# A change to a kernel

A Trainium2 kernel in Tile. Each change is traced through the code before it is run; then its result is given, and at the end why.

## The inputs

From the reference program:

~~~python
D_MODEL = 1024
BATCH = 1
SEQ = 256
DEPTH = 1
CHUNK = 64
RET_HEADS = 4
RET_HEAD_DIM = D_MODEL // 8
RET_WIDTH = RET_HEADS * RET_HEAD_DIM
POOL_WINDOWS = (2, 4, 8, 16)
POOL_GROUPS = len(POOL_WINDOWS)
POOL_GROUP_DIM = D_MODEL // 8
POOL_WIDTH = POOL_GROUPS * POOL_GROUP_DIM
MIX_WIDTH = RET_WIDTH + POOL_WIDTH
IN_WIDTH = 4 * RET_WIDTH + POOL_WIDTH
D_FF = ((8 * D_MODEL // 3 + 127) // 128) * 128
CONV_WIDTH = 3
ROPE_BASE = 10000.0
LN_EPS = 1e-5
RMS_EPS = 1e-6
DEEPNORM_ALPHA = (2.0 * DEPTH) ** 0.25
DEEPNORM_BETA = (8.0 * DEPTH) ** -0.25
Q_BLOCK = 128
HG_HEADS = 8
HG_DK = 128
HG_DV = D_MODEL // HG_HEADS
HG_KW = HG_HEADS * HG_DK
HG_VW = HG_HEADS * HG_DV
FOX_HEADS = 8
FOX_DH = 128
FOX_W = FOX_HEADS * FOX_DH
MEM_LEN = 256
MEM_HEADS = 4
MEM_DH = D_MODEL // MEM_HEADS
D_FF_2 = 2816
N_BRANCH = 2
EPS = 1e-6
IN_SPLITS = [HG_KW, HG_KW, HG_VW, HG_VW, FOX_W, FOX_W, FOX_W, FOX_HEADS, N_BRANCH * D_MODEL]
IN_COLS = sum(IN_SPLITS)
def setup_inputs(seed=0):
    out = dict(first_inputs(seed))
    for name, value in second_inputs(seed + 1).items():
        if name != "x":
            out[name + "_2"] = value
    return out
def setup_inputs(seed=0):
    import zlib
    import numpy as np
    out = dict(_drawn_inputs(seed))
    spreads = {}
    factors = {'conv_b': 8.0, 'b_gate_2': 8.0, 'ffn2_pre_g_2': 3.106, 'ffn2_post_g_2': 4.236}
    for name, (base, spread) in spreads.items():
        noise = np.random.default_rng([zlib.crc32(name.encode()), seed]).standard_normal(out[name].shape)
        drawn = base * np.exp(spread * noise) if base else spread * noise
        out[name] = __import__('jax').numpy.asarray(drawn.astype(out[name].dtype))
    for name, factor in factors.items():
        out[name] = (out[name] * factor).astype(out[name].dtype)
    return out
~~~

## The kernel

This version passes the check below. Parts that the changes do not touch are left out, as marked.

~~~python
from contextlib import ExitStack
import concourse.bass as bass
import concourse.tile as tile
from concourse import mybir
from concourse._compat import with_exitstack
F32 = mybir.dt.float32
F32R = mybir.dt.float32r
U8 = mybir.dt.uint8
AF = mybir.ActivationFunctionType
ALU = mybir.AluOpType
MULT, ADD, SUB, MIN, MAX = ALU.mult, ALU.add, ALU.subtract, ALU.min, ALU.max
D = 1024
T = 256
KD = 8
NFF = 22
LN_EPS = 1e-5
RMS_EPS = 1e-6
ALPHA = 2.0 ** 0.25
RING = 6
RAW = 6
SLOTS = 54
COLS = [
    ("pool_scale", 4), ("ln1_g", 8), ("ln1_b", 8), ("conv_w0", 22), ("conv_w1", 22), ("conv_w2", 22),
    ("conv_b", 22), ("ln2_g", 8), ("ln2_b", 8), ("f1_pre", 8), ("f1_post", 8), ("mix_pre", 8),
    ("lb0", 8), ("lb1", 8), ("hg_g", 8), ("b_gate", 16), ("mix_post", 8), ("mem_pre", 8),
    ("mem_kv", 8), ("mem_post", 8), ("f2_pre", 8), ("f2_post", 8), ("fox_b", 1),
]
COL = {}
_n = 0
for _name, _w in COLS:
    COL[_name] = _n
    _n += _w
NCOL = _n
TAB = [("fmask", 256), ("ident", 128), ("sel", 8)]
TAB1 = [("ropeC", 256), ("ropeS", 256), ("dt", 1024), ("win", 1536)]
TOFF = {}
_n = 0
for _name, _w in TAB:
    TOFF[_name] = (_n, _w)
    _n += _w
NTAB = _n
for _name, _w in TAB1:
# ... lines 43 to 45 left out
LEVELS = (0, 1, 2, 4, 8, 16)
MOFF = [0, 128, 192, 256, 320, 384, 448]
FILL1, FILL2, FILL3, FILL4 = ["k"] * 4, ["k"] * 4, ["v"] * 2, ["v"] * 2
def make_plan():
    plan = []
    cnt = {}
    def add(name, n=1):
        for _ in range(n):
            plan.append((name, cnt.setdefault(name, 0)))
            cnt[name] += 1
    def fill(kinds):
        for k in kinds:
            add("mk") if k == "k" else add("mv", 2)
# ... lines 59 to 81 left out
    add("brb", 8)
    add("gt", 8)
    add("ga", 8)
    add("bra", 8)
    add("wo2", 8)
    fill(FILL4)
    add("mq", 8)
    add("mo", 8)
    for _ in range(NFF):
        add("gate2"), add("up2")
    add("down2", NFF)
    return plan
PLAN = make_plan()
NP = len(PLAN)
class Stream:
    def __init__(self, nc, w, raw_p, ring_p):
        self.nc, self.w, self.raw_p, self.ring_p = nc, w, raw_p, ring_p
        self.raw = {}
        self.parts = {}
        self.n_dma = self.n_hi = self.n_split = self.n_take = self.n_done = 0
    def _dma(self):
        t = self.raw_p.tile([128, 1024], F32, tag="raw", name="raw")
        self.nc.sync.dma_start(out=t, in_=self.w[self.n_dma])
        self.raw[self.n_dma] = t
        self.n_dma += 1
    def _hi(self):
        self.prefetch()
        hi = self.ring_p.tile([128, 1024], F32R, tag="hi", name="whi")
        self.nc.scalar.copy(out=hi, in_=self.raw[self.n_hi])
        self.parts[self.n_hi] = hi
        self.n_hi += 1
    def _lo(self):
        i = self.n_split
        if self.n_hi <= i:
            self._hi()
        lo = self.ring_p.tile([128, 1024], F32R, tag="lo", name="wlo")
        self.nc.vector.tensor_sub(out=lo, in0=self.raw.pop(i), in1=self.parts[i])
        self.parts[i] = (self.parts[i], lo)
        self.n_split += 1
        self.prefetch()
    def prefetch(self):
        while self.n_dma < min(NP, self.n_split + RAW):
            self._dma()
    def take(self, name):
        i = self.n_take
        assert PLAN[i][0] == name, (i, PLAN[i], name)
        while self.n_split <= i:
            self._lo()
        self.n_take += 1
        return self.parts[i]
    def done(self, n=1):
        for _ in range(n):
            del self.parts[self.n_done]
            self.n_done += 1
    def pump(self, lag=1, most=None):
        if most is None:
            most = 1 if self.n_hi - self.n_take >= RING - 2 else 2
        while most and self.n_hi < min(NP, self.n_done - lag + RING):
            self._hi()
            most -= 1
        self.flush(1)
    def flush(self, keep=0):
        while self.n_split < self.n_hi - keep:
            self._lo()
@with_exitstack
def tile_model(ctx: ExitStack, tc: tile.TileContext, w, xT, memT, memt, cols, tabs, masks, wpool, wfb, outT):
    nc = tc.nc
    PE, ACT, DVE = nc.tensor, nc.scalar, nc.vector
    const = ctx.enter_context(tc.tile_pool(name="const", bufs=1))
    raw_p = ctx.enter_context(tc.tile_pool(name="raw", bufs=RAW))
    ring_p = ctx.enter_context(tc.tile_pool(name="ring", bufs=RING))
    act_p = ctx.enter_context(tc.tile_pool(name="act", bufs=SLOTS))
    t1_p = ctx.enter_context(tc.tile_pool(name="t1", bufs=10))
    sm_p = ctx.enter_context(tc.tile_pool(name="sm", bufs=8))
    acc_p = ctx.enter_context(tc.tile_pool(name="acc", bufs=5, space=bass.MemoryType.PSUM))
    att_p = ctx.enter_context(tc.tile_pool(name="att", bufs=2, space=bass.MemoryType.PSUM))
    st_p = ctx.enter_context(tc.tile_pool(name="st", bufs=1, space=bass.MemoryType.PSUM))
    ctx.enter_context(tc.manual_schedule())
    def slot(name, dt=F32, shape=(128, 2, 256)):
        return act_p.tile(list(shape), dt, tag="u2", name=name)
    def t1(name="t1", dt=F32):
        return t1_p.tile([128, 256], dt, tag="t1", name=name)
    def small(name, n=2):
        return sm_p.tile([128, n], F32, tag="sm", name=name)
    def acc():
        return acc_p.tile([128, 512], F32, tag="acc", name="acc")
    def att():
        return att_p.tile([128, 512], F32, tag="att", name="att")
    class Act:
        def __init__(self, name, n, dt=F32, lazy=True):
            self.name, self.dt, self.t = name, dt, [None] * ((n + 1) // 2)
        def __getitem__(self, k):
            if self.t[k // 2] is None:
                self.t[k // 2] = slot(f"{self.name}{k // 2}", self.dt)
            return self.t[k // 2][:, k % 2, :]
        def pair(self, k):
            self[2 * k]
            return self.t[k]
    class HL:
        def __init__(self, name, n):
            self.h, self.l = Act(name + "h", n, F32R), Act(name + "l", n, F32R)
        def __getitem__(self, k):
            return self.h[k], self.l[k]
    c_sb = const.tile([128, NCOL], F32, name="c_sb")
    tab = const.tile([128, NTAB], F32, name="tab")
    mk_sb = const.tile([128, MOFF[-1]], U8, name="mk_sb")
# ... lines 188 to 191 left out
    wfb_sb = const.tile([128, 64], F32, name="wfb_sb")
    ones = const.tile([128, 1], F32, name="ones")
    eps = const.tile([128, 4], F32, name="eps")
    dummy = const.tile([128, 1], F32, name="dummy")
    sel = const.tile([40, 8], F32R, name="sel")
    onerow = const.tile([8, 256], F32, name="onerow")
    lb = const.tile([128, 2, 8], F32, name="lb")
    a_buf = [const.tile([128, 3, 2, 128], F32, name=f"a_buf{i}") for i in range(2)]
    def col(name, i):
        return c_sb[:, COL[name] + i:COL[name] + i + 1]
    def tb(name):
        a, n = TOFF[name]
        return tab[:, a:a + n]
    ident = tb("ident")
    EPS_LN, EPS_RMS, EPS_HALF = eps[:, 0:1], eps[:, 1:2], eps[:, 2:3]
    ws = Stream(nc, w, raw_p, ring_p)
    def mm3(out, wp, ws_, xp, start, stop):
        wh, wl = ws_(wp[0]), ws_(wp[1])
        PE.matmul(out=out, lhsT=wh, rhs=xp[0], start=start, stop=False)
        PE.matmul(out=out, lhsT=wh, rhs=xp[1], start=False, stop=False)
        PE.matmul(out=out, lhsT=wl, rhs=xp[0], start=False, stop=stop)
    def mm3i(out, xp, xs, wp, ws_, start, stop):
        xh, xl = xs(xp[0]), xs(xp[1])
        wh, wl = ws_(wp[0]), ws_(wp[1])
        PE.matmul(out=out, lhsT=xh, rhs=wh, start=start, stop=False)
        PE.matmul(out=out, lhsT=xh, rhs=wl, start=False, stop=False)
        PE.matmul(out=out, lhsT=xl, rhs=wh, start=False, stop=stop)
    def ksl(k):
        return lambda t: t[:, k * 128:(k + 1) * 128]
    def tok(a):
        return slice(a * 128, (a + 1) * 128)
    def project(name, hl, ps=None):
        wp = ws.take(name)
        ps = ps if ps is not None else acc()[:, 0:256]
        for k in range(KD):
            mm3(ps, wp, ksl(k), hl[k], k == 0, k == KD - 1)
        ws.done()
        return ps
    def project_i(name, hl, before_k=None, after=None):
        ps = [acc(), acc()]
        for p in range(4):
            if before_k:
                before_k(2 * p)
                before_k(2 * p + 1)
            wp = ws.take(name)
            for kk in range(2):
# ... lines 238 to 242 left out
            if after:
                after()
            elif not before_k and p < 3:
                step()
        return ps
    def wave(names, hl, before_k=None, order=range(KD), K=KD):
        wps = [ws.take(n) for n in names]
        pss = [acc() for _ in names]
        order = list(order)
        for j, k in enumerate(order):
            if before_k:
                before_k(k)
            for wp, ps in zip(wps, pss):
                mm3(ps[:, 0:256], wp, ksl(k), hl[k], j == 0, j == K - 1)
        ws.done(len(names))
        return [ps[:, 0:256] for ps in pss]
    bg, bg2 = [], []
    def run_bg(q):
        if q:
            g = q.pop(0)
            try:
                next(g)
                q.insert(min(len(q), 1), g)
            except StopIteration:
                pass
    def tick(n=1):
        for q in (bg, bg2):
            for _ in range(n):
                run_bg(q)
    def step(n=1):
        ws.pump()
        tick(n)
    def drain_bg():
        while bg or bg2:
            tick()
    def tok_sum(st, c, parts):
        for a in range(2):
            for j, p in enumerate(parts):
                PE.matmul(out=st[:, c + a:c + a + 1], lhsT=p[:, tok(a)], rhs=ones, start=j == 0,
                          stop=j == len(parts) - 1)
    def bcast(out, v):
        for a in range(2):
            PE.matmul(out=out[:, tok(a)], lhsT=v[:, a:a + 1].to_broadcast([128, 128]), rhs=ident, start=True,
                      stop=True)
    def rstd_tok(st, c, scale, eps_ap, name, n=2):
        r = small(name, n)
        ACT.activation(out=r, in_=st[:, c:c + n], func=AF.Sqrt, scale=scale, bias=eps_ap)
        DVE.reciprocal(out=r, in_=r)
        return r
    class Presum:
        def __init__(self, n, name):
            self.s, self.first, self.pend, self.name = None, None, None, name
        def add(self, a):
            if self.first is None:
                self.first = a
                return
            if self.pend is not None:
                if self.s is None:
                    self.s = t1(self.name)
                    DVE.tensor_add(out=self.s, in0=self.first, in1=self.pend)
                else:
                    DVE.tensor_add(out=self.s, in0=self.s, in1=self.pend)
            self.pend = a
        def parts(self):
            return [self.s, self.pend]
    behind = []
    def catch_up():
        while behind:
            behind.pop(0)()
    def hilo(hl, k, src):
        ACT.copy(out=hl.h[k], in_=src)
        behind.append(lambda: DVE.tensor_sub(out=hl.l[k], in0=src, in1=hl.h[k]))
    def chain(a, b, per):
        ws.flush()
        a(0)
        for k in range(KD):
            if k + 1 < KD:
                a(k + 1)
            b(k)
            ws.flush()
            fill(per)
        fill_rest()
        fill_late()
    memhl = HL("mem", 8)
    mem_k = Act("mk", 8)
    mem_v = [[slot(f"mv{g}", shape=(128, 512)) for g in range(2)] for _ in range(0)]
    mem_vt = {}
    memR = {}
    filler = {"g": None}
    nmk = [0]
    nmv = [0]
    def fill_gen(kinds):
        late = None
        for kind in kinds:
            ps = att()
            if kind == "k":
                f = nmk[0]
                nmk[0] += 1
                wp = ws.take("mk")
                for k in range(KD):
                    mm3(ps[:, 0:256], wp, ksl(k), memhl[k], k == 0, k == KD - 1)
                    if k == 5 and late:
                        late()
                    if k < KD - 1:
                        yield
                ws.done()
                def late(ps=ps, f=f):
                    DVE.tensor_mul(out=mem_k[f], in0=ps[:, 0:256], in1=memR["bc"])
                    ws.pump()
            else:
                c = nmv[0]
                nmv[0] += 1
                wps = [ws.take("mv"), ws.take("mv")]
                mem_vt[c] = slot(f"mv{c}")
                for a in range(2):
                    for k in range(KD):
                        mm3i(ps[:, a * 256:(a + 1) * 256], memhl[k], lambda t: t[:, tok(a)], wps[k // 4],
                             lambda t: t[:, (k % 4) * 256:(k % 4 + 1) * 256], k == 0, k == KD - 1)
                        if a == 0 and k == 5 and late:
                            late()
                        if a == 0 or k < KD - 1:
                            yield
                ws.done(2)
                def late(ps=ps, vt=mem_vt[c]):
                    for b in range(2):
                        ACT.mul(vt[:, b, :], ps[:, b * 256:(b + 1) * 256], memR["tok"][:, b:b + 1])
                    ws.pump(1, 2)
            yield
        filler["late"] = late
    def fill_late():
        f = filler.pop("late", None)
        if f:
            f()
    def fill_start(kinds):
        filler["g"] = fill_gen(kinds)
    def fill(n):
        g = filler["g"]
        while g is not None and n:
            try:
                next(g)
            except StopIteration:
                filler["g"] = g = None
            n -= 1
    def fill_rest():
        fill(10 ** 6)
    x = Act("x", 8)
    for j in range(4):
        nc.scalar.dma_start(out=x.pair(j), in_=xT[:, j * 512:(j + 1) * 512])
    ws.prefetch()
    nc.gpsimd.dma_start(out=c_sb, in_=cols)
    nc.gpsimd.dma_start(out=rope_sb, in_=tabs[:, NTAB:NTAB + 512])
    for i in range(2):
        nc.gpsimd.dma_start(out=dt_sb[i], in_=tabs[:, NTAB + 512 * (i + 1):NTAB + 512 * (i + 2)])
    for i in range(3):
        nc.gpsimd.dma_start(out=win_sb[i], in_=tabs[:, NTAB + 512 * (i + 3):NTAB + 512 * (i + 4)])
    nc.gpsimd.dma_start(out=tab, in_=tabs[:, 0:NTAB])
# ... lines 399 to 405 left out
    for i in range(2):
        nc.gpsimd.memset(a_buf[i], 0.0)
    def preload(func):
        ACT.activation(out=dummy, in_=ones, func=func)
    warm = const.tile([128, 512], F32R, name="warm")
    DVE.memset(warm.bitcast(F32), 0.0)
# ... lines 412 to 415 left out
    def x_parts(k):
        if k % 2 == 0:
            j = k // 2
            ACT.copy(out=hl.h.pair(j), in_=x.pair(j))
            DVE.tensor_sub(out=hl.l.pair(j), in0=x.pair(j), in1=hl.h.pair(j))
    def after_p():
        ws.pump()
    pps = project_i("p", hl, before_k=x_parts, after=after_p)
    p_sb = [slot(f"p{a}", shape=(128, 512)) for a in range(2)]
    for a in range(2):
        ACT.copy(out=p_sb[a], in_=pps[a])
    ws.pump()
    vps = project_i("v", hl)
    v_sb = [slot(f"v{a}", shape=(128, 512)) for a in range(2)]
    for a in range(2):
        ACT.copy(out=v_sb[a], in_=vps[a])
    ws.pump()
    mixin = HL("mix", 8)
    ret = Act("ret", 4)
# ... lines 435 to 437 left out
    def rope(ps, out):
        sw = slot("sw")
        for p0, p1 in ((0, 64), (64, 0)):
            ACT.copy(out=sw[p0:p0 + 64], in_=ps[p1:p1 + 64])
        cs, sn = (rope_sb[:, i:i + 1, :].to_broadcast([128, 2, 256]) for i in range(2))
        DVE.tensor_mul(out=out, in0=ps, in1=cs)
        DVE.tensor_mul(out=sw, in0=sw, in1=sn)
        DVE.tensor_add(out=out, in0=out, in1=sw)
    def retention(h, qk):
# ... lines 447 to 451 left out
        DVE.tensor_mul(out=s[:, 0:256], in0=sc[:, 0:256], in1=dt)
        DVE.tensor_mul(out=s[:, 256:384], in0=sc[:, 256:384], in1=dt[:, 0:128])
# ... lines 454 to 457 left out
        PE.matmul(out=o[:, 128:256], lhsT=v_sb[1][:, hs], rhs=s[:, 256:384], start=False, stop=True)
        ACT.copy(out=ret[h], in_=o[:, 0:256])
        sq = t1("rsq")
        ACT.square(out=sq, in_=o[:, 0:256])
        yield
        st = st_p.tile([128, 512], F32, tag="st", name="st")
# ... lines 464 to 466 left out
        st = st_p.tile([128, 512], F32, tag="st", name="st")
        bcast(st[:, 256:512], r)
        DVE.tensor_mul(out=ret[h], in0=ret[h], in1=st[:, 256:512])
# ... lines 470 to 478 left out
    nc.gpsimd.tensor_copy(out=mk_sb, in_=mkf[:, 0:MOFF[-1]])
    nc.gpsimd.dma_start(out=wfb_sb, in_=wfb)
    def mem_prep():
        ss = small("mss", 4)
        for k in range(8):
            g = col("mem_kv", k)
            ACT.mul(memhl.h[k], mem_in[k], g)
            if k % 2:
                j = k // 2
                ACT.activation(out=mem_tok[j], in_=mem_tok[j], func=AF.Square, accum_out=ss[:, j:j + 1])
                yield
            DVE.scalar_tensor_tensor(out=memhl.l[k], in0=mem_in[k], scalar=g, in1=memhl.h[k], op0=MULT, op1=SUB)
        r = const.tile([128, 2], F32, name="memRt")
        DVE.tensor_add(out=r, in0=ss[:, 0:4:2], in1=ss[:, 1:4:2])
        ACT.activation(out=r, in_=r, func=AF.Sqrt, scale=1.0 / D, bias=EPS_RMS)
        DVE.reciprocal(out=r, in_=r)
        yield
        st = st_p.tile([128, 512], F32, tag="st", name="st")
        bcast(st[:, 256:512], r)
        rb = const.tile([128, 256], F32, name="memRb")
        ACT.copy(out=rb, in_=st[:, 256:512])
        memR["tok"], memR["bc"] = r, rb
    pooled = Act("pooled", 4)
    def pool_group(gi):
# ... lines 503 to 508 left out
        PE.matmul(out=o[:, 128:256], lhsT=p_sb[1][:, gs], rhs=wn[2], start=False, stop=True)
        ACT.copy(out=pooled[gi], in_=o[:, 0:256])
        yield
        y = att()
# ... lines 513 to 515 left out
        DVE.scalar_tensor_tensor(out=mixin.l[4 + gi], in0=y[:, 0:256], scalar=sc, in1=mixin.h[4 + gi],
                                 op0=MULT, op1=SUB)
    for gi in range(4):
        bg2.append(pool_group(gi))
    bg2.append(mem_prep())
    for h in range(4):
        qk = slot(f"qk{h}")
        ps = acc()
        for i, n in enumerate(("q", "k")):
            project(n, hl, ps[:, i * 256:(i + 1) * 256])
            if i == 0:
                step()
        rope(ps.rearrange("p (i t) -> p i t", i=2), qk)
        step()
        bg.append(retention(h, qk))
    gps = [acc(), acc()]
    for h in range(4):
        project("g", hl, gps[h // 2][:, (h % 2) * 256:(h % 2 + 1) * 256])
        step(2)
    drain_bg()
    preload(AF.Silu)
    for j in range(2):
        ACT.activation(out=sg.pair(j), in_=gps[j].rearrange("p (h t) -> p h t", h=2), func=AF.Silu)
    for j in range(2):
        DVE.tensor_mul(out=ret.pair(j), in0=ret.pair(j), in1=sg.pair(j))
        ACT.copy(out=mixin.h.pair(j), in_=ret.pair(j))
        DVE.tensor_sub(out=mixin.l.pair(j), in0=ret.pair(j), in1=mixin.h.pair(j))
    class LnSums:
        def __init__(self):
            self.z = Act("z", 8)
            self.s, self.q = Presum(8, "lns"), Presum(8, "lnq")
        def evac(self, f, ps):
            z = self.z[f]
            DVE.scalar_tensor_tensor(out=z, in0=x[f], scalar=ALPHA, in1=ps, op0=MULT, op1=ADD)
            sq = t1("lsq")
            ACT.square(out=sq, in_=z)
            self.s.add(z)
            self.q.add(sq)
        def finish(self, f1, f2):
            fill(f1)
            st = st_p.tile([128, 512], F32, tag="st", name="st")
            tok_sum(st, 0, self.s.parts())
            tok_sum(st, 2, self.q.parts())
            m = small("lnm")
            v = small("lnv")
# ... lines 561 to 564 left out
            DVE.tensor_scalar_max(out=v, in0=v, scalar1=0.0)
            ACT.activation(out=r[:, 0:2], in_=v, func=AF.Sqrt, scale=1.0, bias=EPS_LN)
            DVE.reciprocal(out=r[:, 0:2], in_=r[:, 0:2])
            DVE.scalar_tensor_tensor(out=r[:, 2:4], in0=m, scalar=-1.0, in1=r[:, 0:2], op0=MULT, op1=MULT)
            fill(f2)
            st2 = st_p.tile([128, 512], F32, tag="st", name="st")
# ... lines 571 to 573 left out
        def norm(self, k):
            z = self.z[k]
            DVE.tensor_mul(out=z, in0=z, in1=self.st[:, 0:256])
            DVE.tensor_add(out=z, in0=z, in1=self.st[:, 256:512])
        def affine(self, k, xk, g, b):
            ACT.activation(out=xk, in_=self.z[k], func=AF.Identity, scale=col(g, k), bias=col(b, k))
    ln = LnSums()
    pss = wave(["wo1"] * 4, mixin, order=[4, 5, 6, 7, 0, 1, 2, 3])
    for f in range(4):
        ln.evac(f, pss[f])
        step()
    for f in range(4, 8):
        ln.evac(f, project("wo1", mixin))
        if f < 7:
            step()
    drain_bg()
    preload(AF.Sqrt)
    fill_start(FILL1)
    ln.finish(5, 9)
    preload(AF.Silu)
    x1 = Act("x1", 8)
    hl = HL("h", 8)
    def ln1_k(k):
        ln.affine(k, x1[k], "ln1_g", "ln1_b")
        ACT.copy(out=hl.h[k], in_=x1[k])
        DVE.tensor_sub(out=hl.l[k], in0=x1[k], in1=hl.h[k])
    hid = HL("hid0", NFF)
    def conv_gate(f, pg):
        h = t1("ch")
        ACT.activation(out=h, in_=pg, func=AF.Identity, scale=col("conv_w2", f), bias=col("conv_b", f))
        catch_up()
        DVE.scalar_tensor_tensor(out=h[:, 1:256], in0=pg[:, 0:255], scalar=col("conv_w1", f), in1=h[:, 1:256],
                                 op0=MULT, op1=ADD)
        DVE.scalar_tensor_tensor(out=h[:, 2:256], in0=pg[:, 0:254], scalar=col("conv_w0", f), in1=h[:, 2:256],
                                 op0=MULT, op1=ADD)
        ACT.activation(out=h, in_=h, func=AF.Silu)
        return h
    def conv_val(f, h, pv):
        DVE.tensor_mul(out=h, in0=h, in1=pv)
        hilo(hid, f, h)
        ws.pump()
    chain(ln.norm, ln1_k, 3)
    pss = wave(["gate0", "val0"] * 2, hl)
# ... lines 617 to 623 left out
    def down(name, hid, evac):
# ... lines 625 to 627 left out
        for f in range(8):
            ps = acc()
            for k in range(NFF):
# ... lines 631 to 635 left out
                if n % 8 == 0:
                    ws.done()
                    if n < 176:
                        ws.pump()
            evac(f, ps[:, 0:256])
            if f == 1:
                preload(AF.Sqrt)
    lb_t = [small(f"lb{i}", 8) for i in range(3)]
    def lb_make():
        l0, l1 = c_sb[:, COL["lb0"]:COL["lb0"] + 8], c_sb[:, COL["lb1"]:COL["lb1"] + 8]
        m, e0, e1 = lb_t
        DVE.tensor_max(m, l0, l1)
        DVE.tensor_sub(out=e0, in0=l0, in1=m)
        DVE.tensor_sub(out=e1, in0=l1, in1=m)
        ACT.activation(out=e0, in_=e0, func=AF.Exp)
        ACT.activation(out=e1, in_=e1, func=AF.Exp)
        DVE.tensor_add(out=m, in0=e0, in1=e1)
        DVE.reciprocal(out=m, in_=m)
        DVE.tensor_mul(out=lb[:, 0, :], in0=e0, in1=m)
        DVE.tensor_scalar(out=lb[:, 1, :], in0=lb[:, 0, :], scalar1=-1.0, scalar2=1.0, op0=MULT, op1=ADD)
# ... lines 656 to 658 left out
    class Rms:
        def __init__(self, name, n=8):
            self.p = Presum(n, name)
        def add_sq(self, src):
            sq = t1("sq")
            ACT.square(out=sq, in_=src)
            self.p.add(sq)
        def stage1(self, scale=1.0 / D, e=None):
            self.st = st_p.tile([128, 512], F32, tag="st", name="st")
            tok_sum(self.st, 0, self.p.parts())
            self.r = rstd_tok(self.st, 0, scale, EPS_RMS if e is None else e, "rstd")
        def stage2(self):
            bcast(self.st[:, 256:512], self.r)
            self.bc = self.st[:, 256:512]
        def to_sbuf(self):
            b = t1_p.tile([128, 256], F32, tag="rbc", name="rbc", bufs=2)
            ACT.copy(out=b, in_=self.bc)
            self.bc = b
    class Post:
        def __init__(self):
            self.f = Act("f", 8)
            self.rms = Rms("pf")
        def evac(self, f, ps):
            ACT.copy(out=self.f[f], in_=ps)
            self.rms.add_sq(ps)
        def finish(self, half, f1, f2):
            fill(f1)
            if half:
                self.rms.stage1(4.0 / D, EPS_HALF)
            else:
                self.rms.stage1()
            fill(f2)
            self.rms.stage2()
        def apply(self, k, g):
            f = self.f[k]
            DVE.tensor_mul(out=f, in0=f, in1=self.rms.bc)
            DVE.scalar_tensor_tensor(out=x[k], in0=f, scalar=col(g, k), in1=x[k], op0=MULT, op1=ADD)
    class Pre:
        def __init__(self, g):
            self.g, self.hl, self.rms = g, HL("h", 8), Rms("px")
        def make(self, k):
            g = col(self.g, k)
            ACT.mul(self.hl.h[k], x[k], g)
            DVE.scalar_tensor_tensor(out=self.hl.l[k], in0=x[k], scalar=g, in1=self.hl.h[k], op0=MULT, op1=SUB)
            self.rms.add_sq(x[k])
        def in_wave(self, k):
            if k == 6:
                self.rms.stage1()
    def swiglu(names, pre):
        hid = HL("hid", NFF)
        gate, up, dn = names
        def gate_evac(pg):
            catch_up()
            g = t1("sw_g")
            DVE.tensor_mul(out=g, in0=pg, in1=pre.rms.bc)
            ACT.activation(out=g, in_=g, func=AF.Silu)
            return g
        def up_evac(f, g, pu):
            u = t1("sw_u")
            DVE.tensor_mul(out=u, in0=pu, in1=pre.rms.bc)
            DVE.tensor_mul(out=u, in0=u, in1=g)
            hilo(hid, f, u)
            ws.pump()
        pss = wave([gate, up] * 2, pre.hl, before_k=pre.in_wave)
        pre.rms.stage2()
        preload(AF.Silu)
        pre.rms.to_sbuf()
        pg = project(gate, pre.hl)
        for f in range(2):
            g = gate_evac(pss[2 * f])
            ws.pump(1, 1)
            up_evac(f, g, pss[2 * f + 1])
        g = gate_evac(pg)
        ws.pump()
        up_evac(2, g, project(up, pre.hl))
        for f in range(3, NFF):
            g = gate_evac(project(gate, pre.hl))
            ws.pump()
            up_evac(f, g, project(up, pre.hl))
        post = Post()
        down(dn, hid, post.evac)
# ... lines 740 to 744 left out
    def ln2_k(k):
        ln.affine(k, x2[k], "ln2_g", "ln2_b")
        pre.make(k)
# ... lines 748 to 755 left out
    oa = Act("oa", 8)
    oa_rms = Presum(8, "poa")
    i_sb = {}
    hg_done = []
    def hgrn(hp, qa, ka, fa):
        A = a_buf[hp % 2]
# ... lines 762 to 764 left out
        def odd(v, m):
            return v.rearrange("p n (j two c) -> p n j two c", two=2, c=m)[:, :, :, 1, :]
        def level_mm(m):
            n = 64 if m else 128
            s = att()[:, 0:4 * n].rearrange("p (g c) -> p g c", c=n)
            for t in range(2):
                for h in range(2):
                    q = qa[:, h:h + 1, tok(t)]
                    PE.matmul(out=s[:, 2 * t + h, :], lhsT=ka[:, h, tok(t)], rhs=odd(q, m)[:, 0] if m else q[:, 0],
                              start=True, stop=True)
            return s
        Ad = A[:, 0:2].rearrange("p t h c -> p (t h) c")
        def merge(s, m):
            li = LEVELS.index(m)
            mk = mk_sb[:, MOFF[li]:MOFF[li + 1]].unsqueeze(1).to_broadcast([128, 4, MOFF[li + 1] - MOFF[li]])
            if m == 0:
                DVE.copy_predicated(Ad, mk, s)
            else:
                DVE.copy_predicated(odd(Ad, m), mk.rearrange("p n (j c) -> p n j c", c=m),
                                    s.rearrange("p n (j c) -> p n j c", c=m))
        s = level_mm(0)
        merge(s, 0)
        DVE.tensor_mul(out=qa, in0=qa, in1=fa)
        yield
        for m in (1, 2, 4, 8, 16, 32, 64):
# ... lines 790 to 792 left out
            else:
                for j, b in enumerate(range(0, 128, 2 * m)):
                    ACT.copy(out=Ad[b:b + m, :, b + m:b + 2 * m], in_=s[b:b + m, :, j * m:(j + 1) * m])
            tv = Tm.rearrange("p (j two) -> p j two", two=2)
            qv = qa.rearrange("p h (j two m) -> p (h j) two m", two=2, m=m)
# ... lines 798 to 812 left out
        for h in range(2):
            PE.matmul(out=s[:, h * 128:(h + 1) * 128], lhsT=ka[:, h, 0:128], rhs=qa[:, h, 128:256], start=True,
                      stop=True)
        ACT.copy(out=A[:, 2], in_=s[:, 0:256].rearrange("p (h c) -> p h c", h=2))
        yield
        o = att()
# ... lines 819 to 823 left out
        ov = o.rearrange("p (h t) -> p h t", h=2)
        ACT.copy(out=oa.pair(hp), in_=ov)
        for h in range(2):
            sq = t1("osq")
            ACT.square(out=sq, in_=ov[:, h, :])
            oa_rms.add(sq)
        hg_done.append(hp)
    ips = project_i("ia", hl, after=ws.pump, before_k=pre.in_wave)
    pre.rms.stage2()
    preload(AF.Sigmoid)
    pre.rms.to_sbuf()
    def i_evac(g, ips):
        i_sb[g] = [slot(f"i{g}{a}", shape=(128, 512)) for a in range(2)]
        for a in range(2):
            ACT.mul(i_sb[g][a], ips[a], pre.rms.r[:, a:a + 1])
    hn = HL("hn", 8)
    hn_k = [0]
    def hn_make():
        if hn_k[0] == 0:
            i_evac(0, ips)
        for k in range(hn_k[0], hn_k[0] + 2):
            z = t1("hz")
            DVE.scalar_tensor_tensor(out=z, in0=x[k], scalar=col("mix_pre", k), in1=pre.rms.bc, op0=MULT, op1=MULT)
            catch_up()
            hilo(hn, k, z)
        hn_k[0] += 2
        ws.pump()
    i_evac(1, project_i("ia", hl, after=hn_make))
    catch_up()
    hl = hn
    credit = {"h": 0.0}
    def mix_step(rate=0.65):
        ws.pump()
        credit["h"] += rate
        if credit["h"] >= 1.0:
            credit["h"] -= 1.0
            run_bg(bg)
        run_bg(bg2)
    for hp in range(4):
        qa, ka, fa = slot("qa"), slot("ka"), slot("fa")
        for h in range(2):
            hd = 2 * hp + h
            ps = project("fa", hl)
            z = t1("fz")
            ACT.activation(out=z, in_=ps, func=AF.Sigmoid)
            ACT.activation(out=fa[:, h, :], in_=z, func=AF.Identity, scale=lb[:, 1, hd:hd + 1],
                           bias=lb[:, 0, hd:hd + 1])
            ACT.activation(out=ka[:, h, :], in_=fa[:, h, :], func=AF.Identity, scale=-1.0, bias=1.0)
            mix_step()
            ps = project("qa", hl)
            z = t1("qz")
            ACT.activation(out=z, in_=ps, func=AF.Sigmoid)
            DVE.tensor_mul(out=qa[:, h, :], in0=ps, in1=z)
            mix_step()
        bg.append(hgrn(hp, qa, ka, fa))
    wfb_h = const.tile([128, 64], F32R, name="wfb_h")
    wfb_l = const.tile([128, 64], F32R, name="wfb_l")
    chl = const.tile([40, 256], F32R, name="chl")
    DVE.memset(chl.bitcast(F32), 0.0)
    ACT.copy(out=wfb_h, in_=wfb_sb)
    DVE.tensor_sub(out=wfb_l, in0=wfb_sb, in1=wfb_h)
    ACT.copy(out=sel, in_=tb("sel")[0:40, :])
    fps = acc()
    for k in range(KD):
        mm3(fps[0:8, 0:256], (wfb_h, wfb_l), lambda t: t[:, k * 8:(k + 1) * 8], hl[k], k == 0, k == KD - 1)
    def fox_c():
        z, nz, e = t1("cz"), t1("cn"), t1("ce")
        z, nz, e = z[0:8, :], nz[0:8, :], e[0:8, :]
        DVE.tensor_scalar_add(out=z, in0=fps[0:8, 0:256], scalar1=c_sb[0:8, COL["fox_b"]:COL["fox_b"] + 1])
        DVE.scalar_tensor_tensor(out=nz, in0=z, scalar=-1.0, in1=z, op0=MULT, op1=MIN)
        ACT.activation(out=e, in_=nz, func=AF.Exp)
        ACT.activation(out=e, in_=e, func=AF.Ln, bias=1.0)
        yield
        DVE.scalar_tensor_tensor(out=z, in0=z, scalar=0.0, in1=e, op0=MIN, op1=SUB)
        DVE.tensor_tensor_scan(nz, onerow, z, 0.0, op0=MULT, op1=ADD)
        ACT.copy(out=chl[0:8, :], in_=nz)
        DVE.tensor_sub(out=chl[32:40, :], in0=nz, in1=chl[0:8, :])
    ob = HL("ob", 8)
    vb_sb = {}
    def fox(h, qk):
        vb = vb_sb[h // 4]
        hs = slice((h % 4) * 128, (h % 4 + 1) * 128)
# ... lines 906 to 914 left out
        DVE.tensor_tensor_reduce(out=p[:, 0:128], in0=sc[:, 0:128], in1=fm[:, 128:256], scale=1.0, scalar=3e38,
                                 op0=ADD, op1=MIN, accum_out=mn[:, 0:1])
        DVE.tensor_tensor_reduce(out=p[:, 128:384], in0=sc[:, 256:512], in1=fm, scale=1.0, scalar=3e38,
                                 op0=ADD, op1=MIN, accum_out=mn[:, 1:2])
        yield
        ACT.activation(out=p[:, 0:128], in_=p[:, 0:128], func=AF.Exp, scale=-1.0, bias=mn[:, 0:1],
                       accum_out=sm[:, 0:1])
        ACT.activation(out=p[:, 128:384], in_=p[:, 128:384], func=AF.Exp, scale=-1.0, bias=mn[:, 1:2],
                       accum_out=sm[:, 1:2])
        DVE.reciprocal(out=sm, in_=sm)
        DVE.tensor_scalar_mul(out=p[:, 0:128], in0=p[:, 0:128], scalar1=sm[:, 0:1])
        DVE.tensor_scalar_mul(out=p[:, 128:384], in0=p[:, 128:384], scalar1=sm[:, 1:2])
# ... lines 927 to 930 left out
        pT = slot("fpT", shape=(128, 512))
        ACT.copy(out=pT[:, 0:384], in_=pt[:, 0:384])
        yield
        o = att()
        PE.matmul(out=o[:, 0:256], lhsT=vb[0][:, hs], rhs=pT[:, 0:256], start=True, stop=False)
        PE.matmul(out=o[:, 128:256], lhsT=vb[1][:, hs], rhs=pT[:, 256:384], start=False, stop=True)
        ACT.copy(out=ob.h[h], in_=o[:, 0:256])
        yield
        DVE.tensor_sub(out=ob.l[h], in0=o[:, 0:256], in1=ob.h[h])
    bg2.append(fox_c())
    nscale = -1.0 / float(128) ** 0.5
    for g in range(2):
        vps = project_i("vb", hl, after=mix_step)
        vb_sb[g] = [slot(f"vb{g}{a}", shape=(128, 512)) for a in range(2)]
        for a in range(2):
            ACT.copy(out=vb_sb[g][a], in_=vps[a])
        for h in range(4 * g, 4 * g + 4):
            qkh = slot("fqk")
            ps = project("kb", hl)
            ACT.copy(out=qkh[:, 1, :], in_=ps)
            mix_step()
            ps = project("qb", hl)
            ACT.mul(qkh[:, 0, :], ps, nscale)
            mix_step()
            bg2.append(fox(h, qkh))
    gates = Act("gates", 8)
    raw = []
    for f in range(8):
        ps = project("gt", hl)
        if bg2 or raw and f < 2:
            ACT.activation(out=gates[f], in_=ps, func=AF.Identity, bias=col("b_gate", f))
            raw.append(f)
        else:
            ACT.activation(out=gates[f], in_=ps, func=AF.Sigmoid, bias=col("b_gate", f))
        mix_step()
    while bg2:
        run_bg(bg2)
    yb = Act("yb", 8)
    for f in range(8):
        ACT.copy(out=yb[f], in_=project("brb", ob))
        mix_step()
    for f in raw:
        ACT.activation(out=gates[f], in_=gates[f], func=AF.Sigmoid)
    for f in range(8):
        ps = project("gt", hl)
        z = t1("gz")
        ACT.activation(out=z, in_=ps, func=AF.Sigmoid, bias=col("b_gate", 8 + f))
        DVE.tensor_mul(out=yb[f], in0=yb[f], in1=z)
        mix_step()
    u = HL("u", 8)
    sgs = Act("sgs", 8)
    def u_make(h):
        catch_up()
        DVE.scalar_tensor_tensor(out=sgs[h], in0=oa[h], scalar=col("hg_g", h), in1=sgs[h], op0=MULT, op1=MULT)
        hilo(u, h, sgs[h])
    n_u = 0
    for h in range(8):
        ps = project("ga", hl)
        z = t1("gz")
        ACT.activation(out=z, in_=ps, func=AF.Sigmoid)
        DVE.tensor_mul(out=sgs[h], in0=ps, in1=z)
        mix_step(1.0)
        while n_u < h and n_u // 2 in hg_done and n_u < h:
            u_make(n_u)
            n_u += 1
    drain_bg()
    for h in range(n_u, 8):
        u_make(h)
    catch_up()
    y = HL("y", 8)
    orms = Rms("x")
    orms.p = oa_rms
    def y_evac(f, pa):
        DVE.tensor_mul(out=gates[f], in0=gates[f], in1=orms.bc)
        DVE.tensor_mul(out=gates[f], in0=pa, in1=gates[f])
        DVE.tensor_add(out=gates[f], in0=gates[f], in1=yb[f])
        catch_up()
        hilo(y, f, gates[f])
    def o_rms(k):
        if k == 4:
            preload(AF.Sqrt)
            orms.stage1()
        if k == 7:
            orms.stage2()
            orms.to_sbuf()
    pss = wave(["bra"] * 4, u, before_k=o_rms)
    ws.pump()
    ps4 = project("bra", u)
    for f in range(4):
        y_evac(f, pss[f])
        ws.pump(1, 1)
    y_evac(4, ps4)
    ws.pump()
    for f in range(5, 8):
        y_evac(f, project("bra", u))
        ws.pump()
    catch_up()
    preload(AF.Sqrt)
    post = Post()
    pss = wave(["wo2"] * 4, y)
    for f in range(4):
        post.evac(f, pss[f])
        ws.pump()
    for f in range(4, 8):
        post.evac(f, project("wo2", y))
        if f < 7:
            ws.pump()
    fill_start(FILL4)
    post.finish(False, 5, 5)
    pre = Pre("mem_pre")
    chain(lambda k: post.apply(k, "mix_post"), pre.make, 4)
    mq = Act("mq", 8)
    mo_in = HL("moi", 8)
    att_done = []
    def mem_att(h):
        sc = att()
        for a in range(2):
            for e in range(2):
                PE.matmul(out=sc[:, a * 256:(a + 1) * 256], lhsT=mq[2 * h + e][:, tok(a)], rhs=mem_k[2 * h + e],
                          start=e == 0, stop=e == 1)
        p = slot("mp")
        mn, sm = small("mmn"), small("msm")
        DVE.tensor_reduce(out=mn, in_=sc.rearrange("p (a s) -> p a s", a=2), axis=mybir.AxisListType.X, op=MIN)
        for a in range(2):
            ACT.activation(out=p[:, a, :], in_=sc[:, a * 256:(a + 1) * 256], func=AF.Exp, scale=-1.0,
                           bias=mn[:, a:a + 1], accum_out=sm[:, a:a + 1])
        DVE.reciprocal(out=sm, in_=sm)
# ... lines 1058 to 1064 left out
        pT = slot("mpT")
        ACT.copy(out=pT, in_=pt.rearrange("p (s t) -> p s t", s=2))
        yield
        o = att()
# ... lines 1069 to 1072 left out
        ov = o.rearrange("p (e t) -> p e t", e=2)
        ACT.copy(out=mo_in.h.pair(h), in_=ov)
        DVE.tensor_sub(out=mo_in.l.pair(h), in0=ov, in1=mo_in.h.pair(h))
        att_done.append(h)
    pss = wave(["mq"] * 4, pre.hl, before_k=pre.in_wave)
    pre.rms.stage2()
    preload(AF.Exp)
    pre.rms.to_sbuf()
    R = pre.rms.bc
    ps4 = project("mq", pre.hl)
    def mq_evac(f, ps):
        DVE.scalar_tensor_tensor(out=mq[f], in0=ps, scalar=-1.0 / 16.0, in1=R, op0=MULT, op1=MULT)
    for f in range(4):
        mq_evac(f, pss[f])
        if f % 2:
            bg.append(mem_att(f // 2))
    tick(2)
    ws.pump(1, 1)
    mq_evac(4, ps4)
    for f in range(5, 8):
        mq_evac(f, project("mq", pre.hl))
        if f % 2:
            bg.append(mem_att(f // 2))
        ws.pump()
        tick(2)
    def mo_k(k):
        if k in (2, 4, 6):
            tick(2)
        while k // 2 not in att_done:
            tick()
    post = Post()
    pss = wave(["mo"] * 4, mo_in, before_k=mo_k)
    preload(AF.Sqrt)
    for f in range(4):
        post.evac(f, pss[f])
        ws.pump()
    for f in range(4, 8):
        post.evac(f, project("mo", mo_in))
        if f < 7:
            ws.pump()
    post.finish(False, 0, 0)
    pre = Pre("f2_pre")
# ... lines 1115 to 1117 left out
    for k in range(8):
        post2.apply(k, "f2_post")
        if k % 2:
            nc.sync.dma_start(out=outT[:, (k - 1) * 256:(k + 1) * 256], in_=x.pair(k // 2))
def _tables():
    import numpy as np
    tabs = np.zeros((128, NTAB1), np.float32)
    def put(name, v):
        a, n = TOFF[name]
        tabs[:v.shape[0], a:a + n] = v
# ... lines 1128 to 1138 left out
        same = (j // 64) == (i // 64)
# ... lines 1140 to 1164 left out
def _pieces(inputs):
    import numpy as np
    def ii(a):
        K, F = a.shape
        v = a.reshape(K // 128, 128, F // 128, 128).transpose(2, 0, 1, 3).reshape(-1, 8, 128, 128)
        return v.transpose(0, 2, 1, 3).reshape(-1, 128, 1024)
    def tokens(a, n):
        K, F = a.shape
        per = 1024 // n
        v = a.reshape(K // 128 // per, per, 128, F // n, n).transpose(3, 0, 2, 1, 4)
        return v.reshape(-1, 128, 1024)
# ... lines 1176 to 1191 left out
    p["gt"] = ii(w2[:, 7 * c + 8:])
    p["bra"], p["brb"], p["wo2"] = ii(a["w_branch_a_2"][0]), ii(a["w_branch_b_2"][0]), ii(a["w_out_2"][0])
    p["mq"], p["mo"] = ii(a["w_mq_2"][0]), ii(a["w_mo_2"][0])
    wkv = a["w_mkv_2"][0]
    p["mk"], p["mv"] = ii(wkv[:, :c]), tokens(wkv[:, c:], 256)
    out = np.empty((NP, 128, 1024), np.float32)
    for i, (name, n) in enumerate(PLAN):
        out[i] = p[name][n]
    wfb = w2[:, 7 * c:7 * c + 8].reshape(8, 128, 8).transpose(1, 0, 2).reshape(128, 64)
    return out, wfb
def kernel(**inputs):
# ... lines 1203 to 1209 left out
    def feat(t):
        return t.reshape(T, 8, 128).transpose(2, 1, 0).reshape(128, 2048)
# ... lines 1212 to 1236 left out
    args = [nc.dram_tensor(k, v.shape, mybir.dt.from_np(v.dtype), kind="ExternalInput").ap() for k, v in arrays.items()]
    args.append(nc.dram_tensor("out_0_dram", (128, 2048), F32, kind="ExternalOutput").ap())
# ... lines 1239 to 1244 left out
~~~

## The check

Each version is built for the chip and then run in the instruction-level simulator with its race detector on. The run must end, and the outputs must be finite and agree with the reference within bounds. A version can fail by a data race, a semaphore race, a deadlock, NaN or inf, wrong values, a read of memory that it has not written, or a refusal by the build. The simulator fills memory that was never written with NaN and refuses most reads of bytes that still belong to an earlier tile. Tile gives a tile its slot at its first write; tiles of one tag take their slots in the order in which the code first writes them, while other ready work may be reordered; a deadlock over slots is found when the kernel is built. The race detector takes semaphore waits and drains, with what follows from them, as order. Queue order serves between TensorE's matmuls and transposes, except in the row-tile case below; on another engine it does not order a compute instruction's write after an earlier compute instruction's read, whatever the distance. It also counts as data races, when nothing orders them, two engines on one PSUM bank and 32-partition quadrant, reads included; two matmuls from different row tiles of one tiling mode into one bank and quadrant; and two Pool instructions in which different Q7 cores both read or both write the same 16 partitions, the cores being counted from each operand's start partition. A wait on an engine's compute instruction covers its earlier compute instructions. Most reads of SBUF or PSUM bytes last written under another tensor's name are refused, padding included.

## Change 1, to the kernel above

~~~diff
--- before.py
+++ after.py
@@ -16,9 +16,9 @@
 LN_EPS = 1e-5
 RMS_EPS = 1e-6
 ALPHA = 2.0 ** 0.25
-RING = 6
-RAW = 6
-SLOTS = 54
+RING = 9
+RAW = 12
+SLOTS = 48
 COLS = [
     ("pool_scale", 4), ("ln1_g", 8), ("ln1_b", 8), ("conv_w0", 22), ("conv_w1", 22), ("conv_w2", 22),
     ("conv_b", 22), ("ln2_g", 8), ("ln2_b", 8), ("f1_pre", 8), ("f1_post", 8), ("mix_pre", 8),
@@ -100,27 +100,26 @@
         self.parts = {}
         self.n_dma = self.n_hi = self.n_split = self.n_take = self.n_done = 0
     def _dma(self):
-        t = self.raw_p.tile([128, 1024], F32, tag="raw", name="raw")
-        self.nc.sync.dma_start(out=t, in_=self.w[self.n_dma])
+        t = self.raw_p.tile([128, 1024], F32R, tag="raw", name="raw")
+        self.nc.sync.dma_start(out=t.bitcast(F32), in_=self.w[self.n_dma])
         self.raw[self.n_dma] = t
         self.n_dma += 1
     def _hi(self):
         self.prefetch()
         hi = self.ring_p.tile([128, 1024], F32R, tag="hi", name="whi")
-        self.nc.scalar.copy(out=hi, in_=self.raw[self.n_hi])
+        self.nc.scalar.copy(out=hi, in_=self.raw[self.n_hi].bitcast(F32))
         self.parts[self.n_hi] = hi
         self.n_hi += 1
     def _lo(self):
         i = self.n_split
         if self.n_hi <= i:
             self._hi()
-        lo = self.ring_p.tile([128, 1024], F32R, tag="lo", name="wlo")
-        self.nc.vector.tensor_sub(out=lo, in0=self.raw.pop(i), in1=self.parts[i])
+        lo = self.raw.pop(i)
+        self.nc.vector.tensor_sub(out=lo, in0=lo.bitcast(F32), in1=self.parts[i])
         self.parts[i] = (self.parts[i], lo)
         self.n_split += 1
-        self.prefetch()
     def prefetch(self):
-        while self.n_dma < min(NP, self.n_split + RAW):
+        while self.n_dma < min(NP, self.n_done + RAW):
             self._dma()
     def take(self, name):
         i = self.n_take
@@ -133,6 +132,7 @@
         for _ in range(n):
             del self.parts[self.n_done]
             self.n_done += 1
+        self.prefetch()
     def pump(self, lag=1, most=None):
         if most is None:
             most = 1 if self.n_hi - self.n_take >= RING - 2 else 2
~~~

### Trace

1. The diff in order.
- Hunk 1: `RING` 6 to 9, `RAW` 6 to 12, `SLOTS` 54 to 48. This touches tags `hi`, `raw` and `u2`.
- Hunk 2: raw tiles become F32R. The DMA writes them through `bitcast(F32)` and the ACT copy reads them the same way. `_lo` drops tag `lo` and subtracts in place into the raw tile. `_lo` no longer prefetches, and the prefetch bound is `n_done + RAW`.
- Hunk 3: `done` prefetches after its deletions.
- No PSUM tile and no hand-written semaphore changes.

2. Space per partition. Before: raw 6×4, hi 6×4, lo 6×4, `u2` 54×2 KiB, giving 24+24+24+108 = 180 KiB. After: raw 12×4, hi 9×4, `u2` 48×2, giving 48+36+96 = 180 KiB. The other pools are unchanged, so the total is exactly the passing one. Space closes.

3. Does the in-place subtraction race with the ACT copy of the same raw bytes? The copy of piece i reads raw[i] and writes hi[i]. `tensor_sub(out=lo, in0=lo.bitcast(F32), in1=self.parts[i])` reads hi[i], so it must wait for that copy, and this also covers the copy's read of raw. Input and output have the same start and step, so each element is read before its own write. Both SBUF inputs start at partition 0. Closed.

4. Are types and names legal? The DMA destination is viewed as F32 and the source is F32, so no cast runs on the sync queue (the Trainium skill, DMA page, ties casts to GpSimd). The matmul reads bytes last written by DVE with an F32R output, under the same tile's name. `warm.bitcast(F32)` shows the view exists. Closed as to the cast and the view.

5. Stream indices. At the start n_done = 0, so pieces 0 to 11 are loaded. After `done()` to 1, piece 12 is loaded into piece 0's slot, whose matmuls are already written. In the middle, piece n_done+11 replaces n_done−1, again already used. At the end `min(NP, ...)` stops it. Does `_hi` ever lack a raw tile? `pump` needs n_hi < n_done−1+9, so its index is at most n_done+7, below n_done+12. A four-wide wave takes up to n_done+3. Piece j in `hi` needs j−9 released, and that piece is below n_done. No cycle in the weight stream on the printed lines.

6. Does every point of the code fit 48 slots of `u2`? Each slot is 2 KiB, and each `Act` of 8 takes 4. The second feed-forward holds x 4, `pre.hl` 8, hid 22, memhl 8 and mem_k up to 4, or 46. That fits, with 2 spare.

7. The mixing phase. Long-lived tiles:
- x 4, read by the later `post.apply`.
- memhl 8, read again by FILL4 after `wo2`.
- mem_k 4, read by `mem_att`.
- mem_vt 2 from FILL3. Its start is in a left-out part, but printed code from the mix phase on starts only FILL4.
- hn 8, read up to `project("ga", hl)`.
- i_sb 4.

Sum 30. Then `qa, ka, fa = slot("qa"), slot("ka"), slot("fa")` for four hp adds 12 while their `hgrn` generators wait: 42.

8. How soon does `hgrn` release them? It is partly left out. The printed yields are one after level 0 and one before the final `o`. With one per level for the seven levels assumed, it takes 10 nexts; more yields only delay it. `credit` gains 0.65 per `mix_step`. hp0 is appended after step 4 with credit 0.6. Runs by step 28: floor(0.6 + 0.65·24) = 16. The first 3 are hp0 alone, then hp0 and hp1 alternate, because `q.insert(min(len(q), 1), g)` keeps the first two turning. hp0 reaches its tenth at run 16, step 28, frees three slots in all, and writes one `oa` pair. After step 28: 42 − 3 + 1 = 40, with i_sb[0] still needed by hp1.

9. `fox` on top of that. vb_sb[0] adds 2 from step 20, and it lives until head 3's output matmul. Each head needs at least 4 nexts by its printed yields, while only 2 mix steps pass per head. fox0 is appended after step 22, so the printed minimum is:
- 23, 24: fox0 n1, n2.
- 25: fox0 n3. 26: fox1 n1. 27: fox0 n4, finished. 28: fox1 n2.
- 29: fox2 n1. 30: fox1 n3. 31: fox2 n2. 32: fox1 n4, finished.

After step 32, vb_sb[1] is written. Live: 40 + vb 4 + `ob` pair 0 (h and l) 2 + fox2's pT 1 + fqk of head 3, 1 = 48. The pool is full.

10. The next first write is `ACT.copy(out=qkh[:, 1, :], in_=ps)` for head 4: number 49. Could hp1's `fa` be free by then? hp1 gets its eighth next at run 19, which needs 0.6 + 0.65n ≥ 19, so n = 29, step 33, written after this copy. So no.

11. Does a count one over rest too heavily on the assumed `hgrn` yields? Carry on. Step 33 frees that `fa` (−1), and fox2 n3 writes `ob` pair 1 (+2) and drops its pT (−1): still 49. Head 5's fqk makes 50 and head 6's makes 51, before hp1 finishes at run 23 (step 39). The excess reaches 3, so losing the two mem_vt from the sum would still leave 49. These counts fit under the old 54.

12. Can the scheduler wait instead? Slots are granted in the order of first writes, and the schedule is manual. The releases that would help come from `fox` and `hgrn` instructions written after the copy. Those for fox3 read vb and fqk and need their own `u2` slots for p and pT, which are first written later and so queue behind number 49. On ACT, the later Exp and copy instructions also sit behind the blocked copy, and the Trainium skill calls that queue strict FIFO. The wait is likely circular.

13. Weighing. The in-place lo closes as to a race by the hi dependency, the longer prefetch by the `n_done + RAW` bound, and space is unchanged. The cut to 48 `u2` slots does not close: the fox/hgrn overlap asks for 49 to 51 live tiles. The remaining doubt is in the left-out generator lines. The forecast is a slot deadlock, found when the kernel is built.

Verdict before the run: it deadlocks (chance of passing: 9 in 100).

### Result

The version deadlocked.

~~~text
DeadlockException: Deadlock detected!
Tile obl1_7992 (needed by I-7993, InstTensorTensor from kernel.py::939) is waiting for a slot of tag 'u2' of pool 'act' (bufs=48); all of that tag's slots are held by fa_6940, fp_7859, fqk_7695, fqk_7781, fqk_7864, fqk_7946, hnh0_6388, hnh1_6415, hnh2_6442, hnh3_6469, hnl0_6392, hnl1_6419, hnl2_6446, hnl3_6473, i10_6479, i11_6480, ka_6785, ka_6939, memh0_761, memh1_768, memh2_815, memh3_822, meml0_763, meml1_770, meml2_817, meml3_824, mk0_1288, mk1_1402, mk2_3710, mk3_3840, mv0_6084, mv1_6165, oa0_7570, oa1_7983, obh0_7532, obh1_7908, obl0_7600, qa_6784, qa_6938, tt_7652, vb00_7243, vb01_7244, [cut]
Tile att_8034 (needed by I-8035, InstMatmult from kernel.py::930) is waiting for a slot of tag 'att' (without tag= or offset=, a tile's tag is its name) of pool 'att' (bufs=2); all of that tag's slots are held by att_7905, att_8025.
Tile raw_8065 (needed by I-8066, InstDMACopy from kernel.py::104) is waiting for a slot of tag 'raw' (without tag= or offset=, a tile's tag is its name) of pool 'raw' (bufs=12); all of that tag's slots are held by raw_7595, raw_7614, raw_7647, raw_7682, raw_7721, raw_7765, raw_7807, raw_7844, raw_7890, raw_7935, raw_7972, raw_8019.
If the tiles on a line above must be live at the same time, raise bufs= for their tag or give some of them another tag.
  line 1239, in kernel: with _tile.TileContext(nc) as tc:
~~~

## Why change 1 failed

Another version passed the same check. Against the failing version (the hunks that bear on the fault; 9 others are left out):

~~~diff
--- before.py
+++ after.py
@@ -16,9 +16,9 @@
 LN_EPS = 1e-5
 RMS_EPS = 1e-6
 ALPHA = 2.0 ** 0.25
-RING = 9
-RAW = 12
-SLOTS = 48
+RING = 8
+RAW = 11
+SLOTS = 52
 COLS = [
     ("pool_scale", 4), ("ln1_g", 8), ("ln1_b", 8), ("conv_w0", 22), ("conv_w1", 22), ("conv_w2", 22),
     ("conv_b", 22), ("ln2_g", 8), ("ln2_b", 8), ("f1_pre", 8), ("f1_post", 8), ("mix_pre", 8),
@@ -852,13 +855,17 @@
     catch_up()
     hl = hn
     credit = {"h": 0.0}
-    def mix_step(rate=0.65):
+    def mix_step(rate=0.8):
         ws.pump()
         credit["h"] += rate
         if credit["h"] >= 1.0:
             credit["h"] -= 1.0
             run_bg(bg)
         run_bg(bg2)
+    wfb_h = const.tile([128, 64], F32R, name="wfb_h")
+    wfb_l = const.tile([128, 64], F32R, name="wfb_l")
+    ACT.copy(out=wfb_h, in_=wfb_sb)
+    DVE.tensor_sub(out=wfb_l, in0=wfb_sb, in1=wfb_h)
     for hp in range(4):
         qa, ka, fa = slot("qa"), slot("ka"), slot("fa")
         for h in range(2):
@@ -949,6 +952,8 @@
             ps = project("kb", hl)
             ACT.copy(out=qkh[:, 1, :], in_=ps)
             mix_step()
+            if g:
+                run_bg(bg2)
             ps = project("qb", hl)
             ACT.mul(qkh[:, 0, :], ps, nscale)
             mix_step()
~~~

The cause is `SLOTS = 48`, down from 54, with the overlap of `hgrn` and `fox` left as it was. The refused tile is `obl1_7992`, first written by `DVE.tensor_sub(out=ob.l[h], ...)`, likely for head 2.

The message prints 42 holders of `u2`:
- 8 `hn`, 8 `memh`/`meml`, 4 `mk`, 2 `mv`
- `i10`, `i11`; 3 of `qa`/`ka` and `fa` at the later pairs' ids plus `qa_6784`, `ka_6785`
- `tt_7652`, 2 `oa`, 3 `ob`, 4 `fqk`, 1 `fp`, 2 `vb`

Six are cut. The list is alphabetical, so they are likely `vb10`, `vb11` and the four `x` pairs, which makes 48.

Rule, from the message and the check's text: a tile takes its slot at its first write, in written order. The releases that would help come from `hgrn` and `fox` work written after this subtraction. The `raw` line is likely downstream; `att_7905` likely holds the `o` that the subtraction reads.

`SLOTS = 54` protected the same lines before. The repair gives 52 slots and retires generators sooner with `rate=0.8` and `if g:` plus `run_bg(bg2)`. That is a real cure. The share of each is not run.

On a chip. The build stops while the instructions are being ordered, so no program exists and nothing reaches a chip.

The trace in hindsight. The forecast was right, by the true cause: too few `u2` slots (steps 7 to 13). The place was wrong.

Step 10, the head 4 copy taken as the write that gets no slot: false. Four `fqk` are live and `obl1_7992` is the one refused. Their ids, 82 to 86 apart, fit four heads with no `vb` projection between, so likely heads 4 to 7.

Step 8, "i_sb[0] still needed by hp1", stands for the moment it describes, after step 28: `oa1_7983` comes only after `fqk_7946`. By the stop hp1 has written it, and no `i00` or `i01` is held.

Step 9 runs `fox` too fast: at its pace fox4 would have read its `fqk` before head 7, yet four `fqk` are held. The trace also names no `tt`: `tt_7652` is held while the `fa` beside `qa_6784` is not, so it likely takes that place and three slots per pair still holds. Step 10's release of `fa` only at the eighth next is then likely false too.

Step 11, "fox2 n3 writes `ob` pair 1 (+2)" at step 33: false. `obh1_7908` comes after `fqk_7864`, the third of the four held, and `obl1_7992` after the fourth, so its running counts of 49 to 51 do not describe the run. Steps 8 to 11 rested on assumed `hgrn` yields and printed minimum `fox` yields.

The result settles step 7's doubt about `mem_vt`: `mv0` and `mv1` are held.

To carry over. When a change cuts the slots of a tag shared by interleaved generators, count the live tiles at the widest overlap, every generator's scratch tiles included, at each first write up to the last head, not only at the first crowded one.
